# A change to a kernel

A Trainium2 kernel in raw Bass for eight cores. Each change is traced through the code before it is run; then its result is given, and at the end why.

## The inputs

From the reference program:

~~~python
D_MODEL = 1024
BATCH = 8
SEQ = 2048
DEPTH = 1
DEC_BATCH = 128
DEC_SEQ = 1
PAST_LEN = 16384
ATTN_HEADS = 8
ATTN_KV_HEADS = 2
ATTN_HEAD_DIM = 64
WINDOW = 128
ATTN_BLOCK = 128
REL_BUCKETS = 32
REL_MAX_DIST = 128
RET_HEADS = 4
RET_DK = 128
RET_DV = 128
RET_CHUNK = 128
ROPE_BASE = 10000.0
D_FF = 2816
LN_EPS = 1e-5
GN_EPS = 1e-6
ALPHA = (2.0 * DEPTH) ** 0.25
BETA = (8.0 * DEPTH) ** -0.25
ATTN_Q = ATTN_HEADS * ATTN_HEAD_DIM
ATTN_KV = ATTN_KV_HEADS * ATTN_HEAD_DIM
RET_QK = RET_HEADS * RET_DK
RET_V = RET_HEADS * RET_DV
IN_COLS = ATTN_Q + 2 * ATTN_KV + 2 * RET_QK + 2 * RET_V + 2 * D_MODEL
def setup_inputs(seed: int = 0) -> dict:
    key = jax.random.key(seed)
    ks = jax.random.split(key, 24)
    f32 = jnp.float32
    def nrm(k, shape, scale):
        return jax.random.normal(k, shape, f32) * scale
    return {
        "x_prompt": nrm(ks[0], (BATCH, SEQ, D_MODEL), 1.0),
        "x_sample": nrm(ks[1], (DEC_BATCH, DEC_SEQ, D_MODEL), 1.0),
        "cache_k_win": nrm(ks[2], (DEPTH, DEC_BATCH, WINDOW, ATTN_KV_HEADS, ATTN_HEAD_DIM), 1.0),
        "cache_v_win": nrm(ks[3], (DEPTH, DEC_BATCH, WINDOW, ATTN_KV_HEADS, ATTN_HEAD_DIM), 1.0),
        "state_ret": nrm(ks[4], (DEPTH, DEC_BATCH, RET_HEADS, RET_DK, RET_DV), 0.3),
        "rel_bias": nrm(ks[5], (REL_BUCKETS, ATTN_HEADS), 0.5),
        "w_in": nrm(ks[6], (DEPTH, D_MODEL, IN_COLS), D_MODEL ** -0.5),
        "attn_sinks": nrm(ks[7], (DEPTH, ATTN_HEADS), 0.5),
        "w_attn_out": nrm(ks[8], (DEPTH, ATTN_Q, D_MODEL), BETA * ATTN_Q ** -0.5),
        "w_ret_out": nrm(ks[9], (DEPTH, RET_V, D_MODEL), BETA * RET_V ** -0.5),
        "w_o": nrm(ks[10], (DEPTH, D_MODEL, D_MODEL), BETA * D_MODEL ** -0.5),
        "ffn1_w_up": nrm(ks[11], (DEPTH, D_MODEL, 2 * D_FF), D_MODEL ** -0.5),
        "ffn1_w_down": nrm(ks[12], (DEPTH, D_FF, D_MODEL), BETA * D_FF ** -0.5),
        "ffn2_w_up": nrm(ks[13], (DEPTH, D_MODEL, 2 * D_FF), D_MODEL ** -0.5),
        "ffn2_w_down": nrm(ks[14], (DEPTH, D_FF, D_MODEL), BETA * D_FF ** -0.5),
        "ln1_g": 1.0 + nrm(ks[15], (DEPTH, D_MODEL), 0.01),
        "ln1_b": nrm(ks[16], (DEPTH, D_MODEL), 0.01),
        "ln2_g": 1.0 + nrm(ks[17], (DEPTH, D_MODEL), 0.01),
        "ln2_b": nrm(ks[18], (DEPTH, D_MODEL), 0.01),
        "ln3_g": 1.0 + nrm(ks[19], (DEPTH, D_MODEL), 0.01),
        "ln3_b": nrm(ks[20], (DEPTH, D_MODEL), 0.01),
    }
~~~

## The kernel

This version passes the check below. Parts that the changes do not touch are left out, as marked.

~~~python
import numpy as np
from contextlib import ExitStack
import concourse.bass as bass
import concourse.mybir as mybir
from concourse.bass_utils import run_bass_kernel_spmd
F32 = mybir.dt.float32
BF16 = mybir.dt.bfloat16
AF = mybir.ActivationFunctionType
ALU = mybir.AluOpType
AX = mybir.AxisListType
NCORES = 8
D = 1024
SEQ = 2048
DFF = 2816
NJ = DFF // 128
NP2 = NJ // 2
NW = 6
NS = 16
SMP = 8
NCOL = 16 + 8 * 128
PAST = 16384
ALPHA = 2.0 ** 0.25
LNC = 0.5 / ALPHA
LNE = 1e-5 / (ALPHA * ALPHA)
# ... lines 25 to 28 left out
GAMMAS = [1.0 - 2.0 ** (-5.0 - h) for h in range(4)]
# ... lines 30 to 77 left out
        self.bank = {}
# ... lines 79 to 89 left out
def place(t):
    return (NS, 0) if t == SMP else (128, 16 + 128 * t)
def tiles_of(blk, st):
    return [SMP] * ((blk, st) in ((0, "f1"), (1, "m"), (1, "f2"))) + [0, 1, 2, 3, 4, 5, 6, 7]
def groups_of(blk, st):
    return [(0, 272, [SMP, 0, 1]) if SMP in tiles_of(blk, st) else (16, 256, [0, 1]), (272, 384, [2, 3, 4]), (656, 384, [5, 6, 7])]
def group_with(t):
    return 0 if t in (SMP, 0, 1) else (1 if t < 5 else 2)
FF = ("f1", "f2")
def up_units(blk, which):
    if (blk, which) == (0, 0):
        first = [(0, 0), (1, 0), (0, 1), (1, 1), (2, 0), (2, 1), (0, 2), (1, 2), (2, 2)]
# ... lines 102 to 108 stand in the diff
def slot_of(which, j):
    return (j + 3 * which) % NW
def ln_list():
    out = []
    for blk in range(2):
        out += [(blk, st, t) for st in ("f1", "m", "f2") for t in tiles_of(blk, st)]
    return out
LNS = ln_list()
LN_AT = {k: i for i, k in enumerate(LNS)}
def lo_of(blk, t):
    return 128 if blk == 0 and t == 0 else 0
# ... lines 120 to 127 stand in the diff
    def din(name, shape):
        return nc.dram_tensor(name, list(shape), F32, kind="ExternalInput").ap()
# ... lines 130 to 163 left out
    with ExitStack() as es:
# ... lines 165 to 169 left out
        def mark(name, *key):
            return sem(name), C.tick(name, *key)
        def landed(name, *key):
            return sem(name), C.tick(name, *key, by=16)
        def done(name, *key):
            return sem(name), C.upto(name, *key)
        ps = es.enter_context(nc.psum_tensor("ps", [128, 8, 512], F32))
# ... lines 177 to 190 left out
        A = Region(SB_BASE, SB_END)
        hTg = [A.alloc([128, 8, n], BF16, "hT") for col, n, tl in groups_of(0, "f1")]
        lg_t = A.alloc([128, D], F32, "lg")
        lb_t = A.alloc([128, D], F32, "lb")
        hx = [A.alloc([128, D], F32, "hx") for _ in range(3)]
# ... lines 196 to 209 left out
        stL = [A.alloc([128, 2, 6], F32, "stL") for _ in range(2)]
        mvL = [A.alloc([128, 8], F32, "mvL") for _ in range(2)]
# ... lines 212 to 218 left out
        qkT32 = A.alloc([128, 8, NS], F32, "qkT32")
        oTs = A.alloc([128, 4, NS], F32, "oTs")
        orTs = A.alloc([128, 8, NS], BF16, "orTs")
        gxS = A.alloc([128, 4, 128], F32, "gxS")
# ... lines 223 to 237 left out
        R = Region(a0, b0)
# ... lines 239 to 243 left out
        qs = [R.alloc([128, 4, 128], F32, "qs") for _ in range(2)]
        tB = R.alloc([128, 4, 128], F32, "tB")
        qaT = R.alloc([128, 2, 4, 384], BF16, "qaT")
        R = Region(b0, u0)
# ... lines 248 to 251 left out
        gx = [R.alloc([128, 4, 128], F32, "gx") for _ in range(2)]
# ... lines 253 to 259 left out
        R = Region(b0 + 34816, u0)
        qsS = [R.alloc([128, 4, 128], F32, "qsS") for _ in range(2)]
# ... lines 262 to 266 left out
        vr32 = at(s0, [128, 512], F32, "vr32")
# ... lines 268 to 271 left out
        R = Region(c0_, s0)
        Sp = [R.alloc([128, 4, 128], F32, "Sp") for _ in range(6)]
        vbc = [R.alloc([128, 4, 128], F32, "vbc") for _ in range(6)]
# ... lines 275 to 282 left out
        def heads(buf, P=128):
            return buf[0:P].rearrange("p h d -> p (h d)")
        def bank2(b, P):
            return ps[0:P, b:b + 2, :].rearrange("p a b -> p (a b)")
        def quads(b, P=128, n=128):
# ... lines 288 to 292 left out
        def hT(kc, col, n):
            g = 0 if col < 272 else (1 if col < 656 else 2)
            o = col - (0, 272, 656)[g]
            return hTg[g][:, kc, o:o + n]
# ... lines 297 to 300 left out
        def _(e):
            held = {}
            turn = {}
            ALL = (0, 1, 2, 3, 4, 5, 6, 7)
# ... lines 305 to 308 left out
            def take(key, freed, banks=ALL):
                i = turn.get(banks, 0)
                turn[banks] = i + 1
                b = banks[i % len(banks)]
                if b in held:
                    e.wait_ge(*done(*held[b]))
                held[b] = freed
                C.bank[key] = b
                return b
# ... lines 318 to 322 left out
            def tr_hT(n):
                t = LNS[n][2]
                P, col = place(t)
# ... lines 326 to 330 left out
            def up_unit(blk, which, u):
                j, g = up_units(blk, which)[u]
                col, n, tl = groups_of(blk, FF[which])[g]
# ... lines 334 to 340 left out
            def down(blk, which, t):
                P, col = place(t)
                n = LN_AT[(blk, FF[which], t)]
                us = [u for u, (j, g) in enumerate(up_units(blk, which)) if g == group_with(t)]
                e.wait_ge(*done("act", blk, which, us[-1]))
                if t == SMP:
                    b = take(("ln", n), ("ln_res", n))
                    for j in range(NJ):
                        for c in range(4):
                            ins = e.matmul(ps[32 * c:32 * c + NS, b, 0:256], lhsT=actT[:, j, 0:NS], rhs=wdn[:, j, c * 256:(c + 1) * 256],
                                           start=(j == 0), stop=(j == NJ - 1))
                    ins.then_inc(*mark("ln_in", n))
                    return
                b = take_pair(("ln", n), ("ln_res", n))
                for dh in range(2):
# ... lines 356 to 361 stand in the diff
                e.wait_ge(*done("d_wqa" if c < 4 else "d_wkv", blk))
                if c == 0:
                    e.wait_ge(*done("hT", LN_AT[(blk, "f1", tl[-1])]))
                b = take(("qk", blk, g, c), ("qk_ev", blk, g, c), SEVEN)
                for kc in range(8):
                    wq = wqa[:, kc, c * 128:(c + 1) * 128] if c < 4 else wkv[:, kc, 0:128]
                    ins = e.matmul(ps[:, b, 0:n], lhsT=wq, rhs=hT(kc, col, n), start=(kc == 0), stop=(kc == 7))
                ins.then_inc(*mark("qk", blk, g, c))
            def project(blk, t, name, w, lo, n, freed):
                P, col = place(t)
                e.wait_ge(*done("d_" + w, blk))
# ... lines 373 to 378 stand in the diff
            def p_qr(blk, t):
                project(blk, t, "qr", "wqr", 0, 512, ("qs", blk, t, 0))
            def p_kr(blk, t):
                project(blk, t, "kr", "wkr", 0, 512, ("qs", blk, t, 1))
            def p_vr(blk, t):
                project(blk, t, "vr", "wvr", 0, 512, ("vr32",) if t == SMP else ("vsc", blk, t))
# ... lines 385 to 440 left out
            def ret_out(blk, t):
                first = blk == 0 and t == 0
# ... lines 443 to 498 left out
            def smp_slot(s):
# ... lines 500 to 505 left out
                if s == 4:
# ... lines 507 to 527 stand in the diff
                        ins = e.transpose(out=b[:, h * 128:h * 128 + NS], in_=rgS[0:NS, h, :], identity=idb[0:NS, 0:NS])
                    ins.then_inc(*mark("ortr", 0, SMP))
# ... lines 530 to 542 left out
            def chunk(blk, g, f):
                col, n, tl = groups_of(blk, "m")[g]
# ... lines 545 to 556 left out
            def out_proj(blk, t):
                P, col = place(t)
# ... lines 559 to 584 left out
            for blk in range(2):
                tl = tiles_of(blk, "f1")
                f1 = [LN_AT[(blk, "f1", t)] for t in tl]
                units = up_units(blk, 0)
                for u, (j, g) in enumerate(units):
# ... lines 590 to 595 stand in the diff
                        b = take(("su", q), ("su_cp", q))
                        e.matmul(ps[:, b, :], lhsT=cst[:, C_J:C_J + 128], rhs=G[:, 2 * q:2 * q + 2, :].rearrange("p a b -> p (a b)"),
                                 start=True, stop=True).then_inc(*mark("su_mm", q))
                e.wait_ge(*done("d_wdn", blk, 0, NP2 - 1))
                for i, t in enumerate(tl):
                    down(blk, 0, t)
# ... lines 602 to 658 left out
                l4, l5, l6, l7 = [LN_AT[(blk, "m", t)] for t in (4, 5, 6, 7)]
# ... lines 660 to 665 left out
                tr_hT(l4)
                units = up_units(blk, 1)
# ... lines 668 to 686 stand in the diff
                P = place(LNS[n][2])[0]
                e.wait_ge(*done("ln_h", n))
                if n >= 2 and ("tr", n - 2) in C.at:
                    e.wait_ge(*done("tr", n - 2))
                e.copy(out=hb[n % 2][0:P], in_=hx[n % 3][0:P]).then_inc(*mark("hb", n))
            def ev_hT(n):
                P, col = place(LNS[n][2])
                e.wait_ge(*done("tr", n))
                e.copy(out=hT(slice(0, 8), col, P),
                       in_=half(C.bank.get(("tr", n), 0)).rearrange("p (a b) -> p a b", b=128)[:, :, 0:P]).then_inc(*mark("hT", n))
            def silu(blk, which, u):
# ... lines 698 to 701 left out
                e.activation(out=sg[u % 2][:, 0:n], in_=ps[:, C.bank.get(("up", blk, which, u, 0), 0), 0:n],
                             func=AF.Silu).then_inc(*mark("silu", blk, which, u))
            def ev_qs(blk, t, i):
                P = place(t)[0]
                name = "qr" if i == 0 else "kr"
# ... lines 707 to 714 stand in the diff
                    e.wait_ge(*done("ri", blk, t - 2))
                e.copy(out=qkT[t % 2][:].rearrange("p a b -> p (a b)"), in_=half(C.bank.get(("qkT", blk, t), 0))).then_inc(*mark("qkT", blk, t))
# ... lines 717 to 734 left out
            def ev_va(blk, t):
# ... lines 736 to 738 left out
                if t == SMP:
                    e.copy(out=kvout[0:P, :], in_=ps[0:P, b, 0:256]).then_inc(*mark("kvout", 0))
                    e.copy(out=kvb[0:P, :], in_=ps[0:P, b, 0:256]).then_inc(*mark("kvb"))
                elif blk == 1 and t == 7:
                    e.copy(out=va[:, t + 1, :], in_=ps[:, b, 128:256]).then_inc(*mark("va", blk, t))
                    e.copy(out=kvout[:], in_=ps[:, b, 0:256]).then_inc(*mark("kvout", 1))
# ... lines 745 to 756 stand in the diff
                e.wait_ge(*done("gn_sh", blk, t))
                if t != SMP and t > 0:
                    e.wait_ge(*done("rg", blk, t - 1))
                for h in range(4):
                    ins = e.activation(out=(onS if t == SMP else on)[0:P, h, :], in_=ps[0:P, b, h * 128:(h + 1) * 128], func=AF.Identity,
                                       scale=mvG[0:P, h, 3:4], bias=mvG[0:P, h, 4:5])
                ins.then_inc(*mark("gn", blk, t))
            def ev_orT(blk, t):
                P, col = place(t)
                e.wait_ge(*done("ortr", blk, t))
                b = half(C.bank.get(("orT", blk, t), 0))
                if t == SMP:
                    e.copy(out=orTs[:, 4:8, :], in_=b.rearrange("p (a b) -> p a b", b=128)[:, 0:4, 0:NS]).then_inc(*mark("orT", blk, t))
                    return
                e.copy(out=orT[:, :, col:col + P], in_=b.rearrange("p (a b) -> p a b", b=128)).then_inc(*mark("orT", blk, t))
# ... lines 772 to 774 left out
            def smp_slot(s):
                if s == 1:
                    e.wait_ge(*done("s_qktr"))
                    e.copy(out=qkT32[:].rearrange("p a b -> p (a b)"), in_=ps[:, C.bank.get(("s_qkT",), 0), 0:128]).then_inc(*mark("s_qkT"))
                    e.wait_ge(*done("d_KT", 0))
                    e.wait_ge(*done("qk_ev", 0, 0, 4))
                    e.copy(out=KT[:, :, 0], in_=kaT[:, 0:NS]).then_inc(*mark("s_kT"))
                if s == 3:
                    e.wait_ge(*done("s_negm"))
                    e.activation(out=p_s[:], in_=ps[:, C.bank.get(("s_eT",), 0), 0:128], func=AF.Exp, bias=smS[:, 1:2],
                                 accum_out=smS[:, 2:3]).then_inc(*mark("s_exp"))
                    e.activation(out=smS[:, 3:4], in_=sinkp[:], func=AF.Exp, bias=smS[:, 1:2]).then_inc(*mark("s_sink"))
                if s == 4:
                    e.wait_ge(*done("s_ptr"))
                    e.copy(out=pT_s[:].rearrange("p b h -> p (b h)"), in_=half(C.bank.get(("s_pT",), 0))[:, 0:128]).then_inc(*mark("s_pT"))
# ... lines 790 to 804 stand in the diff
                    ev_PT(blk, 7, 1)
                if f == 1:
                    ev_Sb(blk, 7)
                    tanh_gr(blk, 7)
                    ev_orT(blk, 6)
                    group_out(blk, 7)
# ... lines 811 to 814 left out
            def tanh_gate(blk, g, f, k):
# ... lines 816 to 820 left out
                e.activation(out=th[f % 2][k][:, 0:n], in_=ps[:, C.bank.get(("pb", blk, g, f, 2 * k), 0), 0:n], func=AF.Tanh,
                             scale=0.5).then_inc(*mark("th%d" % k, blk, g, f))
            e.wait_ge(*done("d_cst"))
            e.copy(out=idb[:], in_=ident).then_inc(*mark("idb"))
            e.wait_ge(*done("su_mm", "tt"))
            e.copy(out=TTs[:], in_=ps[0:8, C.bank.get(("su", "tt"), 0), 0:128]).then_inc(*mark("su_cp", "tt"))
            e.wait_ge(*done("su_mm", "bias"))
            e.copy(out=bias_s[:], in_=ps[:, C.bank.get(("su", "bias"), 0), 0:8]).then_inc(*mark("su_cp", "bias"))
            for blk in range(2):
                tl = tiles_of(blk, "f1")
# ... lines 831 to 836 stand in the diff
                        e.copy(out=BT[:, 2 * q:2 * q + 2, :].rearrange("p a b -> p (a b)"), in_=ps[:, C.bank.get(("su", q), 0), :]).then_inc(*mark("su_cp", q))
                for i, t in enumerate(tl):
                    if i >= 2:
                        ev_hT(f1[i - 2])
                    cast_hb(f1[i])
                ev_qs(blk, 0, 0)
                ev_qs(blk, 0, 1)
                ev_hT(f1[-2])
# ... lines 845 to 851 stand in the diff
                    ev_qs(0, SMP, 1)
                ev_qs(blk, 1, 0)
# ... lines 854 to 898 left out
                l4, l5, l6, l7 = [LN_AT[(blk, "m", t)] for t in (4, 5, 6, 7)]
                cast_hb(l4)
                late.append(l4)
                for n in late[:-1]:
                    ev_hT(n)
                late = [l4]
# ... lines 905 to 929 stand in the diff
                h = hx[n % 3][0:P]
                e.wait_ge(*done("d_hx%d" % (n % 3), n))
                e.wait_ge(*done("ln_in", n))
                if t == SMP:
                    for c in range(4):
                        q = hx[n % 3][0:P, c * 256:(c + 1) * 256]
                        ins = e.scalar_tensor_tensor(out=q, in0=ps[32 * c:32 * c + P, C.bank.get(("ln", n), 0), 0:256], scalar=LNC, in1=q,
                                                     op0=ALU.mult, op1=ALU.add)
                    ins.then_inc(*mark("ln_res", n))
                else:
                    e.scalar_tensor_tensor(out=h, in0=bank2(C.bank.get(("ln", n), 0), P), scalar=LNC, in1=h, op0=ALU.mult,
                                           op1=ALU.add).then_inc(*mark("ln_res", n))
            def normalize(n):
                blk, st, t = LNS[n]
                P = place(t)[0]
                h, sl, mv = hx[n % 3][0:P], stL[n % 2], mvL[n % 2]
                e.wait_ge(*done("ln_res", n))
                for a in range(2):
                    e.bn_stats(out=sl[0:P, a, :], in_=hx[n % 3][0:P, a * 512:(a + 1) * 512]).then_inc(*mark("dve"))
                own()
                e.bn_aggr(out=mv[0:P, 0:2], in_=sl[0:P].rearrange("p a b -> p (a b)")).then_inc(*mark("dve"))
                own()
                e.wait_ge(*done("d_ln", blk, st))
                e.tensor_scalar(out=mv[0:P, 2:3], in0=mv[0:P, 1:2], scalar1=LNE, scalar2=None, op0=ALU.add).then_inc(*mark("ln_var", n))
                e.scalar_tensor_tensor(out=h, in0=h, scalar=mv[0:P, 0:1], in1=lg_t[0:P], op0=ALU.subtract, op1=ALU.mult).then_inc(*mark("dve"))
                own()
                e.wait_ge(*done("ln_pow", n))
                e.scalar_tensor_tensor(out=h, in0=h, scalar=mv[0:P, 3:4], in1=lb_t[0:P], op0=ALU.mult, op1=ALU.add).then_inc(*mark("ln_h", n))
            def gate_up(blk, which, u):
                j, g = up_units(blk, which)[u]
                col, n, tl = groups_of(blk, FF[which])[g]
# ... lines 961 to 964 left out
            def ev_qk(blk, g, c):
                col, n, tl = groups_of(blk, "f1")[g]
# ... lines 967 to 1013 left out
            def group_stats(blk, t):
                P = place(t)[0]
                e.wait_ge(*done("ri", blk, t))
                if t == SMP:
                    e.wait_ge(*done("gn", blk, 7))
                if t != SMP and t > 0:
                    e.wait_ge(*done("gn", blk, t - 1))
                b = C.bank.get(("ri", blk, t), 0)
                for h in range(4):
                    e.bn_stats(out=stG[0:P, h, :], in_=ps[0:P, b, h * 128:(h + 1) * 128]).then_inc(*mark("dve"))
                own()
                for h in range(4):
                    e.bn_aggr(out=mvG[0:P, h, 0:2], in_=stG[0:P, h, :]).then_inc(*mark("dve"))
                own()
                if t == SMP:
                    e.tensor_scalar(out=mvG[0:P, :, 2:3], in0=mvG[0:P, :, 1:2], scalar1=4.0, scalar2=4.0 * GN_EPS, op0=ALU.mult,
                                    op1=ALU.add).then_inc(*mark("gn_var", blk, t))
                else:
                    e.scalar_tensor_tensor(out=mvG[0:P, :, 2:3], in0=mvG[0:P, :, 1:2], scalar=4.0, in1=cst[0:P, C_EPS:C_EPS + 4].unsqueeze(2),
                                           op0=ALU.mult, op1=ALU.add).then_inc(*mark("gn_var", blk, t))
            def group_shift(blk, t):
                P = place(t)[0]
                e.wait_ge(*done("gn_pow", blk, t))
                e.scalar_tensor_tensor(out=mvG[0:P, :, 4:5], in0=mvG[0:P, :, 0:1], scalar=-1.0, in1=mvG[0:P, :, 3:4], op0=ALU.mult,
                                       op1=ALU.mult).then_inc(*mark("gn_sh", blk, t))
            def scale_v(blk, t):
                e.wait_ge(*done("pj_vr", blk, t))
                if t >= 2:
                    e.wait_ge(*done("ru", blk, t - 2))
# ... lines 1043 to 1053 stand in the diff
                    e.wait_ge(*done("Sb", blk, t - 1))
                e.tensor_tensor(out=heads(Sst), in0=ps[:, C.bank.get(("ru", blk, t), 0), :], in1=heads(Sst), op=ALU.add).then_inc(*mark("dve"))
                own()
                e.tensor_tensor(out=Sst[:], in0=Sst[:], in1=cst[:, C_GC:C_GC + 4].unsqueeze(2).to_broadcast([128, 4, 128]),
                                op=ALU.mult).then_inc(*mark("Sst", blk, t))
            def smp_slot(s):
                if s == 2:
                    for g in range(2):
                        e.wait_ge(*done("s_sc%d" % g))
                        e.tensor_tensor(out=e_s[:, :, g * 4:(g + 1) * 4], in0=ps[:, C.bank.get(("s_sc", g), 0), 0:64].rearrange("p (b h) -> p b h", h=4),
                                        in1=bias_s[:, g * 4:(g + 1) * 4].unsqueeze(1).to_broadcast([128, NS, 4]), op=ALU.add).then_inc(*mark("s_e", g))
                if s == 3:
                    e.wait_ge(*done("s_etr"))
                    e.wait_ge(*done("d_sinkp"))
                    e.tensor_reduce(out=smS[:, 0:1], in_=ps[:, C.bank.get(("s_eT",), 0), 0:128], axis=AX.X, op=ALU.max).then_inc(*mark("dve"))
                    own()
                    e.tensor_scalar(out=smS[:, 1:2], in0=smS[:, 0:1], scalar1=sinkp[:], scalar2=-1.0, op0=ALU.max, op1=ALU.mult).then_inc(*mark("s_negm"))
                    e.wait_ge(*done("s_sink"))
                    e.tensor_tensor(out=smS[:, 4:5], in0=smS[:, 2:3], in1=smS[:, 3:4], op=ALU.add).then_inc(*mark("dve"))
                    own()
# ... lines 1074 to 1090 stand in the diff
                    group_stats(blk, 7)
                if f == 1:
                    group_shift(blk, 7)
# ... lines 1094 to 1097 left out
            def merge(blk, g, f, k):
# ... lines 1099 to 1102 left out
                e.scalar_tensor_tensor(out=t_, in0=t_, scalar=1.0, in1=ps[:, C.bank.get(("pb", blk, g, f, 2 * k + 1), 0), 0:n],
                                       op0=ALU.add, op1=ALU.mult).then_inc(*mark("m%d" % k, blk, g, f))
            e.memset(Sst[:], 0.0)
            e.memset(Lsb[:], MASKV).then_inc(*mark("dve"))
            own()
            e.wait_ge(*done("su_cp", "tt"))
            e.tensor_copy(out=Lsb[:, 128:256], in_=TTs[:]).then_inc(*mark("lsb"))
            for blk in range(2):
# ... lines 1111 to 1116 stand in the diff
                    e.wait_ge(*done("d_sinks"))
                    e.tensor_scalar(out=nsinkb[:], in0=sinkb[:], scalar1=-1.0, scalar2=None, op0=ALU.mult).then_inc(*mark("dve"))
                e.tensor_copy(out=Ssc[:, :, 256:257], in_=sinkb[:].unsqueeze(2)).then_inc(*mark("dve"))
                own()
# ... lines 1121 to 1149 left out
                for g in range(3):
                    back = groups_of(blk, "m")[g - 1][2] if g > 0 else []
                    for f in range(8):
                        merge(blk, g, f, 0)
                        merge(blk, g, f, 1)
                        if g == 0:
                            tail(f, blk)
# ... lines 1157 to 1172 stand in the diff
            def load_up(blk, which, j):
                if j >= NW:
                    e.wait_ge(*done("up", blk, which, last_unit(blk, which, j - NW), 1))
                k = slot_of(which, j)
                e.dma_start(out=wup[k][:].rearrange("p a b c -> p (a b c)"), in_=wup_d[which][j]).then_inc(*landed("d_wup%d" % k, blk, which, j))
            def load_dn(blk, which, q):
                e.dma_start(out=wdn[:, 2 * q:2 * q + 2, :].rearrange("p a b -> p (a b)"), in_=wdn_d[which][q]).then_inc(*landed("d_wdn", blk, which, q))
            def load_x(blk, g):
                col, n, tl = groups_of(blk, "f1")[g]
                if n < hTg[g].shape[2]:
                    e.dma_start(out=hT(slice(0, 8), col, n), in_=xt[blk][g].rearrange("p (a b) -> p a b", a=8)).then_inc(*landed("d_x%d" % g, blk))
# ... lines 1184 to 1212 left out
            def gate_out(blk, t):
                P = place(t)[0]
                e.wait_ge(*done("gn", blk, t))
                e.wait_ge(*done("gx", blk, t))
                if t == SMP:
                    e.tensor_tensor(out=rgS[0:P], in0=onS[0:P], in1=gxS[0:P], op=ALU.mult).then_inc(*mark("rg", blk, t))
                    return
                if t > 0:
                    e.wait_ge(*done("ortr", blk, t - 1))
                e.tensor_tensor(out=rg[:], in0=on[:], in1=gx[t % 2][:], op=ALU.mult).then_inc(*mark("rg", blk, t))
            def smp_kv(x):
                e.wait_ge(*done("d_vbc%d" % (x % 6), x))
                e.wait_ge(*done("d_Sp%d" % (x % 6), x))
                e.tensor_tensor(out=vbc[x % 6][:], in0=vbc[x % 6][:], in1=qkT32[:, 4:8, x].unsqueeze(2).to_broadcast([128, 4, 128]),
                                op=ALU.mult).then_inc(*mark("s_kv", x))
# ... lines 1228 to 1233 left out
            def inv_ln(n):
                P, mv = place(LNS[n][2])[0], mvL[n % 2]
                e.wait_ge(*done("ln_var", n))
                e.tensor_tensor(out=mv[0:P, 3:4], in0=mv[0:P, 2:3], in1=mhalf[0:P], op=ALU.pow).then_inc(*mark("ln_pow", n))
            def inv_gn(blk, t):
                P = place(t)[0]
                e.wait_ge(*done("gn_var", blk, t))
                e.tensor_tensor(out=mvG[0:P, :, 3:4], in0=mvG[0:P, :, 2:3], in1=mhalf[0:P].unsqueeze(1).to_broadcast([P, 4, 1]),
                                op=ALU.pow).then_inc(*mark("gn_pow", blk, t))
# ... lines 1243 to 1248 left out
            for j in range(3, NW):
                load_up(0, 0, j)
            for blk in range(2):
                tl = tiles_of(blk, "f1")
# ... lines 1253 to 1263 stand in the diff
                load_in("wqr", wqr, wr_d["wqr"], blk)
                load_in("wkr", wkr, wr_d["wkr"], blk)
# ... lines 1266 to 1325 left out
                for j in range(NW, NJ + NW):
                    if j < NJ:
# ... lines 1328 to 1338 stand in the diff
                    load_up(1, 0, 1)
                    load_x(1, 1)
                    load_up(1, 0, 2)
# ... lines 1342 to 1348 stand in the diff
            def source(n):
                blk, st, t = LNS[n]
                if st == "f1":
                    return xs if t == SMP else rows(xp, blk, t)
                return rows(h1_d if st == "m" else h2_d, blk, t)
            def target(n):
                blk, st, t = LNS[n]
                if st == "f2":
                    return ys if t == SMP else rows(yp, blk, t)
                return rows(h1_d if st == "f1" else h2_d, blk, t)
            def load_h(n):
                blk, st, t = LNS[n]
                P = place(t)[0]
                if st != "f1":
                    m = LN_AT[(0 if t == SMP and st == "m" else blk, "f1" if st == "m" else "m", t)]
                    e.wait_ge(*done("d_st%d" % (m % 3), m))
# ... lines 1365 to 1370 stand in the diff
                    e.wait_ge(*done("d_st%d" % (n % 3), n))
                    if LNS[n][1] != "f2":
                        e.wait_ge(*done("hb", n))
                    load_h(n + 3)
            def load_ln(i, blk, st):
                e.dma_start(out=lg_t[:], in_=lng[i].partition_broadcast(128)).then_inc(*landed("d_ln", blk, st))
                e.dma_start(out=lb_t[:], in_=lnb[i].partition_broadcast(128)).then_inc(*landed("d_ln", blk, st))
            def load_rot(ri):
                blk, t = ROTS[ri]
                t = 16 if t == SMP else blk * 8 + t
                e.dma_start(out=rot[ri % 2][:], in_=consts_d[:, NC1 + t * 192:NC1 + (t + 1) * 192]).then_inc(*landed("d_rot%d" % (ri % 2), ri))
# ... lines 1382 to 1385 left out
            def smp_store(x):
                e.wait_ge(*done("s_Sn", x))
                e.dma_start(out=ss_out[x], in_=Sp[x % 6][:].rearrange("p h d -> p (h d)")).then_inc(*landed("d_ss%d" % (x % 6), x))
                if x + 6 < NS:
                    smp_load_v(x + 6)
                if x > 0 and x + 5 < NS:
                    e.wait_ge(*done("d_ss%d" % ((x - 1) % 6), x - 1))
                    e.wait_ge(*done("s_so", x - 1))
                    smp_load(x + 5)
# ... lines 1395 to 1409 left out
            for blk in range(2):
# ... lines 1411 to 1442 left out
                if blk == 1:
                    e.wait_ge(*done("kvout", 1))
                    e.dma_start(out=kwp, in_=kvout[:, 0:128]).then_inc(*landed("d_kvo", 1))
                    e.dma_start(out=vwp, in_=kvout[:, 128:256]).then_inc(*landed("d_kvo", 1))
                    e.wait_ge(*done("Sst", 1, 7))
                    e.dma_start(out=sp_out, in_=Sst[:].rearrange("p h d -> p (h d)")).then_inc(*landed("d_out"))
                for t in tiles_of(blk, "m"):
                    put_h(LN_AT[(blk, "m", t)])
                load_ln(2, blk, "f2")
                if blk == 0:
                    e.wait_ge(*done("d_vscr"))
                    e.wait_ge(*done("pb", 0, 2, 7, 3))
                    e.wait_ge(*done("pj_gr", 0, SMP))
# ... lines 1456 to 1464 stand in the diff
            for i in range(3):
                e.wait_ge(sem("d_st%d" % i), C.total["d_st%d" % i])
            for i in range(6):
                e.wait_ge(sem("d_ss%d" % i), C.total["d_ss%d" % i])
# ... lines 1469 to 1497 left out
    for blk in range(2):
        for g, (col, n, tl) in enumerate(groups_of(blk, "f1")):
            m["xt%d%d" % (blk, g)] = by_rows(cols[:, 1024 * blk + col:1024 * blk + col + n])
    return m
def kernel(x_prompt, x_sample, cache_k_win, cache_v_win, state_ret, rel_bias, w_in, attn_sinks,
# ... lines 1503 to 1516 left out
    for c in range(NCORES):
        m = dict(shared)
        sl = slice(c * NS, (c + 1) * NS)
# ... lines 1520 to 1529 left out
    R = list(res.results)
# ... lines 1531 to 1539 left out
~~~

## The check

Each version is built for the chip and then run in the instruction-level simulator with its race detector on. The run must end, and the outputs must be finite and agree with the reference within bounds. A version can fail by a data race, a semaphore race, a deadlock, NaN or inf, wrong values, a read of memory that it has not written, or a refusal by the build. The simulator fills memory that was never written with NaN and refuses most reads of bytes that still belong to an earlier tile.

## Change 1, to the kernel above

~~~diff
--- before.py
+++ after.py
@@ -102,7 +102,7 @@
     elif which == 0:
         first = [(j, g) for g in range(3) for j in range(3)]
     else:
-        first = [(j, g) for g in range(2) for j in range(3)] + [(3, 0), (3, 1), (0, 2), (1, 2), (2, 2), (3, 2)]
+        first = [(j, g) for g in range(2) for j in range(3)] + [(3, 0), (3, 1), (4, 0), (4, 1)] + [(j, 2) for j in range(5)]
     return first + [(j, g) for j in range(1 + max(j for j, g in first), NJ) for g in range(3)]
 def last_unit(blk, which, j):
     return max(i for i, u in enumerate(up_units(blk, which)) if u[0] == j)
@@ -120,8 +120,10 @@
 ROTS = [(0, 0), (0, 1), (0, SMP)] + [(0, t) for t in range(2, 8)] + [(1, t) for t in range(8)]
 ROT_AT = {k: i for i, k in enumerate(ROTS)}
 QK_AT = {0: ((1, 0), (1, 1), (1, 2)), 1: ((1, 3), (1, 4)), 2: ((2, 0), (2, 1)), 3: ((2, 2), (2, 3)), 4: ((2, 4),)}
-SMP_AT = {9 + 3 * x: x for x in range(NS)}
-SMP_END = 60
+NSU = 8
+SMP_AT = {13 + 7 * x: x for x in range(NSU)}
+KV_AT = {(5 + 7 * x) // 3: x for x in range(NSU)}
+SMP_END = 3
 def emit(C):
     C.start()
     nc = bass.Bass("TRN2", target_bir_lowering=False)
@@ -356,6 +358,8 @@
                     for j in range(NJ):
                         ins = e.matmul(ps[0:P, b + dh, :], lhsT=actT[:, j, col:col + P], rhs=wdn[:, j, dh * 512:(dh + 1) * 512],
                                        start=(j == 0), stop=(j == NJ - 1))
+                    if dh == 0 and n == len(LNS) - 1:
+                        ins.then_inc(*mark("ln_in0", n))
                 ins.then_inc(*mark("ln_in", n))
             def qk(blk, g, c):
                 col, n, tl = groups_of(blk, "f1")[g]
@@ -373,6 +377,13 @@
                 e.wait_ge(*done("hT", LN_AT[(blk, "f1", t)]))
                 wt = {"wqr": wqr, "wkr": wkr, "wvr": wvr, "wgr": wgr, "wkv": wkv}[w]
                 b = take((name, blk, t), freed, tail_banks[0])
+                if t == SMP and n == 512:
+                    for kc in range(8):
+                        for h in range(4):
+                            ins = e.matmul(ps[32 * h:32 * h + NS, b, 0:128], lhsT=hT(kc, col, P), rhs=wt[:, kc, h * 128:(h + 1) * 128],
+                                           start=(kc == 0), stop=(kc == 7))
+                    ins.then_inc(*mark("pj_" + name, blk, t))
+                    return
                 for kc in range(8):
                     ins = e.matmul(ps[0:P, b, 0:n], lhsT=hT(kc, col, P), rhs=wt[:, kc, lo:lo + n], start=(kc == 0), stop=(kc == 7))
                 ins.then_inc(*mark("pj_" + name, blk, t))
@@ -507,21 +518,20 @@
                     smp_tr_p()
                 if s == 5:
                     smp_pv()
-            def smp_unit(u):
-                if u - 1 in SMP_AT:
-                    x = SMP_AT[u - 1]
-                    e.wait_ge(*done("s_Sn", x))
-                    b = take(("s_so", x), ("s_oT", x))
-                    for h in range(4):
-                        ins = e.matmul(ps[:, b, h:h + 1], lhsT=Sp[x % 6][:, h, :], rhs=qkT32[:, h, x:x + 1], start=True, stop=True)
-                    ins.then_inc(*mark("s_so", x))
+            def smp_state(x):
+                e.wait_ge(*done("s_Sn", x))
+                b = take(("s_so", x), ("s_oT", x))
+                for h in range(4):
+                    ins = e.matmul(ps[:, b, h:h + 1], lhsT=Sp[x % 6][:, h, :], rhs=qkT32[:, h, x:x + 1], start=True, stop=True)
+                ins.then_inc(*mark("s_so", x))
+            def smp_end(u):
                 if u == SMP_END:
                     e.wait_ge(*done("s_oT", NS - 1))
                     b = take(("ri", 0, SMP), ("gn", 0, SMP))
                     for h in range(4):
                         ins = e.transpose(out=ps[0:NS, b, h * 128:(h + 1) * 128], in_=oTs[:, h, :], identity=ident)
                     ins.then_inc(*mark("ri", 0, SMP))
-                if u == SMP_END + 4:
+                if u == SMP_END + 10:
                     e.wait_ge(*done("rg", 0, SMP))
                     b = half(take(("orT", 0, SMP), ("orT", 0, SMP)))
                     for h in range(4):
@@ -590,6 +600,8 @@
                     if j == 0:
                         e.wait_ge(*done("d_x%d" % g, blk))
                     up_unit(blk, 0, u)
+                    if blk == 1:
+                        smp_end(u)
                 if blk == 0:
                     e.wait_ge(*done("d_G"))
                     for q in range(4):
@@ -668,19 +680,21 @@
                 for u, (j, g) in enumerate(units):
                     if u == 2:
                         tr_hT(l5)
-                    if u == 5:
+                    if u == 6:
                         tr_hT(l6)
-                    if u == 8:
+                    if u == 10:
                         tr_hT(l7)
                     if j == 0:
                         for t in groups_of(blk, "f2")[g][2]:
                             e.wait_ge(*done("hT", LN_AT[(blk, "m", t)]))
                     up_unit(blk, 1, u)
+                    if blk == 0 and u - 1 in SMP_AT:
+                        smp_state(SMP_AT[u - 1])
+                e.wait_ge(*done("d_wdn", blk, 1, NP2 - 1))
+                for i, t in enumerate(tiles_of(blk, "f2")):
+                    down(blk, 1, t)
                     if blk == 0:
-                        smp_unit(u)
-                e.wait_ge(*done("d_wdn", blk, 1, NP2 - 1))
-                for t in tiles_of(blk, "f2"):
-                    down(blk, 1, t)
+                        smp_state(NSU + i)
         @block.scalar
         def _(e):
             def cast_hb(n):
@@ -707,8 +721,14 @@
                 e.wait_ge(*done("pj_" + name, blk, t))
                 if t != SMP and t > 0:
                     e.wait_ge(*done("rot", blk, t - 1, i))
-                e.activation(out=heads((qsS if t == SMP else qs)[i], P), in_=ps[0:P, C.bank.get((name, blk, t), 0), :], func=AF.Identity,
-                             scale=(128.0 ** -0.5 if t == SMP and i == 1 else 1.0)).then_inc(*mark("qs", blk, t, i))
+                b = C.bank.get((name, blk, t), 0)
+                if t == SMP:
+                    for h in range(4):
+                        ins = e.activation(out=qsS[i][0:NS, h, :], in_=ps[32 * h:32 * h + NS, b, 0:128], func=AF.Identity,
+                                           scale=(128.0 ** -0.5 if i == 1 else 1.0))
+                    ins.then_inc(*mark("qs", blk, t, i))
+                    return
+                e.activation(out=heads(qs[i]), in_=ps[:, b, :], func=AF.Identity, scale=1.0).then_inc(*mark("qs", blk, t, i))
             def ev_qkT(blk, t):
                 e.wait_ge(*done("qktr", blk, t))
                 if t >= 2:
@@ -745,12 +765,16 @@
                 else:
                     e.copy(out=va[:, t + 1, :], in_=ps[:, b, 0:128]).then_inc(*mark("va", blk, t))
             def tanh_gr(blk, t):
-                P = place(t)[0]
+                b = C.bank.get(("gr", blk, t), 0)
                 e.wait_ge(*done("pj_gr", blk, t))
-                if t != SMP and t >= 2:
+                if t == SMP:
+                    for h in range(4):
+                        ins = e.activation(out=gxS[0:NS, h, :], in_=ps[32 * h:32 * h + NS, b, 0:128], func=AF.Tanh, scale=0.5)
+                    ins.then_inc(*mark("tgr", blk, t))
+                    return
+                if t >= 2:
                     e.wait_ge(*done("rg", blk, t - 2))
-                e.activation(out=heads(gxS if t == SMP else gx[t % 2], P), in_=ps[0:P, C.bank.get(("gr", blk, t), 0), :], func=AF.Tanh,
-                             scale=0.5).then_inc(*mark("tgr", blk, t))
+                e.activation(out=heads(gx[t % 2]), in_=ps[:, b, :], func=AF.Tanh, scale=0.5).then_inc(*mark("tgr", blk, t))
             def group_out(blk, t):
                 P = place(t)[0]
                 b = C.bank.get(("ri", blk, t), 0)
@@ -790,15 +814,9 @@
                 if s == 5:
                     e.wait_ge(*done("s_pv"))
                     e.copy(out=orTs[:, 0:4, :], in_=ps[:, C.bank.get(("s_pv",), 0), 0:64].rearrange("p (b h) -> p h b", h=4)).then_inc(*mark("s_oaT"))
-            def smp_unit(u):
-                if u - 1 in SMP_AT:
-                    x = SMP_AT[u - 1]
-                    e.wait_ge(*done("s_so", x))
-                    e.copy(out=oTs[:, :, x], in_=ps[:, C.bank.get(("s_so", x), 0), 0:4]).then_inc(*mark("s_oT", x))
-                if u == SMP_END + 1:
-                    group_out(0, SMP)
-                if u == SMP_END + 4:
-                    ev_orT(0, SMP)
+            def ev_state(x):
+                e.wait_ge(*done("s_so", x))
+                e.copy(out=oTs[:, :, x], in_=ps[:, C.bank.get(("s_so", x), 0), 0:4]).then_inc(*mark("s_oT", x))
             def tail(f, blk):
                 if f == 0:
                     ev_PT(blk, 7, 0)
@@ -831,6 +849,10 @@
                 f1 = [LN_AT[(blk, "f1", t)] for t in tl]
                 for u, (j, g) in enumerate(up_units(blk, 0)):
                     silu(blk, 0, u)
+                    if blk == 1 and u == SMP_END + 3:
+                        group_out(0, SMP)
+                    if blk == 1 and u == SMP_END + 10:
+                        ev_orT(0, SMP)
                 if blk == 0:
                     for q in range(4):
                         e.wait_ge(*done("su_mm", q))
@@ -845,7 +867,9 @@
                 if blk == 0:
                     ev_va(0, SMP)
                     e.wait_ge(*done("pj_vr", 0, SMP))
-                    e.copy(out=vr32[0:NS, :], in_=ps[0:NS, C.bank.get(("vr", 0, SMP), 0), :]).then_inc(*mark("vr32"))
+                    for h in range(4):
+                        ins = e.copy(out=vr32[0:NS, h * 128:(h + 1) * 128], in_=ps[32 * h:32 * h + NS, C.bank.get(("vr", 0, SMP), 0), 0:128])
+                    ins.then_inc(*mark("vr32"))
                 ev_va(blk, 0)
                 if blk == 0:
                     ev_qs(0, SMP, 0)
@@ -905,25 +929,55 @@
                 cast_hb(l5)
                 ev_hT(l4)
                 for u, (j, g) in enumerate(up_units(blk, 1)):
-                    if u == 2:
-                        cast_hb(l6)
                     if u == 3:
                         ev_hT(l5)
-                    if u == 5:
+                    if u == 4:
+                        cast_hb(l6)
+                    if u == 6:
                         ev_hT(l6)
+                    if u == 7:
                         cast_hb(l7)
-                    if u == 8:
+                    if u == 10:
                         ev_hT(l7)
                     silu(blk, 1, u)
-                    if blk == 0:
-                        smp_unit(u)
+                    if blk == 0 and u - 1 in SMP_AT:
+                        ev_state(SMP_AT[u - 1])
+                if blk == 0:
+                    for x in range(NSU, NS):
+                        ev_state(x)
         @block.vector
         def _(e):
             def own():
                 e.wait_ge(sem("dve"), max(C.total.get("dve", 0), 1))
             def layer_norm(n):
+                if n == len(LNS) - 1:
+                    last_norm(n)
+                    return
                 add_residual(n)
                 normalize(n)
+            def last_norm(n):
+                blk, st, t = LNS[n]
+                b, sl, mv = C.bank.get(("ln", n), 0), stL[n % 2], mvL[n % 2]
+                h = [hx[n % 3][:, a * 512:(a + 1) * 512] for a in range(2)]
+                e.wait_ge(*done("d_hx%d" % (n % 3), n))
+                for a in range(2):
+                    e.wait_ge(*done("ln_in0" if a == 0 else "ln_in", n))
+                    e.scalar_tensor_tensor(out=h[a], in0=ps[:, b + a, :], scalar=LNC, in1=h[a], op0=ALU.mult, op1=ALU.add).then_inc(*mark("dve"))
+                    own()
+                    e.bn_stats(out=sl[:, a, :], in_=h[a]).then_inc(*mark("dve"))
+                own()
+                e.bn_aggr(out=mv[:, 0:2], in_=sl[:].rearrange("p a b -> p (a b)")).then_inc(*mark("dve"))
+                own()
+                e.wait_ge(*done("d_ln", blk, st))
+                e.tensor_scalar(out=mv[:, 2:3], in0=mv[:, 1:2], scalar1=LNE, scalar2=None, op0=ALU.add).then_inc(*mark("ln_var", n))
+                for a in range(2):
+                    e.scalar_tensor_tensor(out=h[a], in0=h[a], scalar=mv[:, 0:1], in1=lg_t[:, a * 512:(a + 1) * 512], op0=ALU.subtract,
+                                           op1=ALU.mult).then_inc(*mark("dve"))
+                own()
+                e.wait_ge(*done("ln_pow", n))
+                for a in range(2):
+                    e.scalar_tensor_tensor(out=h[a], in0=h[a], scalar=mv[:, 3:4], in1=lb_t[:, a * 512:(a + 1) * 512], op0=ALU.mult,
+                                           op1=ALU.add).then_inc(*mark("ln_h%d" % a, n))
             def add_residual(n):
                 blk, st, t = LNS[n]
                 P = place(t)[0]
@@ -1043,11 +1097,16 @@
                 e.tensor_tensor(out=vsc[t % 2][:], in0=quads(C.bank.get(("vr", blk, t), 0)),
                                 in1=cst[:, C_DK:C_DK + 4].unsqueeze(2).to_broadcast([128, 4, 128]), op=ALU.mult).then_inc(*mark("vsc", blk, t))
             def gate_r(blk, t):
-                P = place(t)[0]
+                b = C.bank.get(("gr", blk, t), 0)
                 e.wait_ge(*done("tgr", blk, t))
-                buf = gxS if t == SMP else gx[t % 2]
-                e.scalar_tensor_tensor(out=heads(buf, P), in0=heads(buf, P), scalar=1.0,
-                                       in1=ps[0:P, C.bank.get(("gr", blk, t), 0), :], op0=ALU.add, op1=ALU.mult).then_inc(*mark("gx", blk, t))
+                if t == SMP:
+                    for h in range(4):
+                        ins = e.scalar_tensor_tensor(out=gxS[0:NS, h, :], in0=gxS[0:NS, h, :], scalar=1.0,
+                                                     in1=ps[32 * h:32 * h + NS, b, 0:128], op0=ALU.add, op1=ALU.mult)
+                    ins.then_inc(*mark("gx", blk, t))
+                    return
+                e.scalar_tensor_tensor(out=heads(gx[t % 2]), in0=heads(gx[t % 2]), scalar=1.0,
+                                       in1=ps[:, b, :], op0=ALU.add, op1=ALU.mult).then_inc(*mark("gx", blk, t))
             def state(blk, t):
                 e.wait_ge(*done("ru", blk, t))
                 if t > 0:
@@ -1074,17 +1133,12 @@
                     e.reciprocal(out=smS[:, 5:6], in_=smS[:, 4:5]).then_inc(*mark("dve"))
                     own()
                     e.tensor_scalar(out=p_s[:], in0=p_s[:], scalar1=smS[:, 5:6], scalar2=None, op0=ALU.mult).then_inc(*mark("s_np"))
-            def smp_unit(u):
-                if u in SMP_AT:
-                    x = SMP_AT[u]
-                    e.wait_ge(*done("s_kv", x))
-                    for h in range(4):
-                        ins = e.scalar_tensor_tensor(out=Sp[x % 6][:, h, :], in0=Sp[x % 6][:, h, :], scalar=float(GAMMAS[h]),
-                                                     in1=vbc[x % 6][:, h, :], op0=ALU.mult, op1=ALU.add)
-                    ins.then_inc(*mark("s_Sn", x))
-                if u == SMP_END:
-                    group_stats(0, SMP)
-                    group_shift(0, SMP)
+            def smp_new(x):
+                e.wait_ge(*done("s_kv", x))
+                for h in range(4):
+                    ins = e.scalar_tensor_tensor(out=Sp[x % 6][:, h, :], in0=Sp[x % 6][:, h, :], scalar=float(GAMMAS[h]),
+                                                 in1=vbc[x % 6][:, h, :], op0=ALU.mult, op1=ALU.add)
+                ins.then_inc(*mark("s_Sn", x))
             def tail(f, blk):
                 if f == 0:
                     state(blk, 7)
@@ -1111,6 +1165,10 @@
                 tl = tiles_of(blk, "f1")
                 for u in range(len(up_units(blk, 0))):
                     gate_up(blk, 0, u)
+                    if blk == 1 and u == SMP_END + 1:
+                        group_stats(0, SMP)
+                    if blk == 1 and u == SMP_END + 2:
+                        group_shift(0, SMP)
                 for t in tl:
                     layer_norm(LN_AT[(blk, "f1", t)])
                 if blk == 0:
@@ -1157,16 +1215,19 @@
                         if f in (1, 4, 7) and f // 3 < len(back):
                             layer_norm(LN_AT[(blk, "m", back[f // 3])])
                 layer_norm(LN_AT[(blk, "m", 5)])
-                layer_norm(LN_AT[(blk, "m", 6)])
+                add_residual(LN_AT[(blk, "m", 6)])
+                add_residual(LN_AT[(blk, "m", 7)])
                 for u in range(len(up_units(blk, 1))):
-                    if u == 0:
-                        add_residual(LN_AT[(blk, "m", 7)])
-                    if u == 3:
+                    if u == 2:
+                        normalize(LN_AT[(blk, "m", 6)])
+                    if u == 5:
                         normalize(LN_AT[(blk, "m", 7)])
                     gate_up(blk, 1, u)
+                    if blk == 0 and u in SMP_AT:
+                        smp_new(SMP_AT[u])
+                for i, t in enumerate(tiles_of(blk, "f2")):
                     if blk == 0:
-                        smp_unit(u)
-                for t in tiles_of(blk, "f2"):
+                        smp_new(NSU + i)
                     layer_norm(LN_AT[(blk, "f2", t)])
         @block.gpsimd
         def _(e):
@@ -1253,11 +1314,18 @@
                 for j in range(NW, NJ):
                     if blk == 1 and j == NW:
                         e.wait_ge(*done("ln_in", LN_AT[(0, "f2", 7)]))
+                    if blk == 1 and j == NW:
+                        inv_gn(0, SMP)
+                    if blk == 1 and j == NW + 1:
+                        gate_out(0, SMP)
                     load_up(blk, 0, j)
                     if j - NW < NP2:
                         load_dn(blk, 0, j - NW)
                 if blk == 0:
                     e.wait_ge(*done("su_mm", 3))
+                else:
+                    for x in range(NS - 6, NS):
+                        e.wait_ge(*done("d_ss%d" % (x % 6), x))
                 load_in("wqa", wqa, wqa_d, blk)
                 load_in("wkv", wkv, wkv_d, blk)
                 e.wait_ge(*done("up", blk, 0, len(up_units(blk, 0)) - 1, 1))
@@ -1328,11 +1396,9 @@
                         load_up(blk, 1, j)
                     if j - NW < NP2:
                         load_dn(blk, 1, j - NW)
-                    if blk == 0 and 1 <= j - NW <= NS:
-                        smp_kv(j - NW - 1)
+                    if blk == 0 and j - NW in KV_AT:
+                        smp_kv(KV_AT[j - NW])
                 if blk == 0:
-                    inv_gn(0, SMP)
-                    gate_out(0, SMP)
                     e.wait_ge(*done("up", 0, 1, len(up_units(0, 1)) - 1, 1))
                     load_x(1, 0)
                     load_up(1, 0, 0)
@@ -1342,7 +1408,9 @@
                     load_x(1, 2)
                     for j in range(3, NW):
                         load_up(1, 0, j)
-                for t in tiles_of(blk, "f2"):
+                for i, t in enumerate(tiles_of(blk, "f2")):
+                    if blk == 0:
+                        smp_kv(NSU + i)
                     inv_ln(LN_AT[(blk, "f2", t)])
         @block.sync
         def _(e):
@@ -1365,6 +1433,11 @@
                 e.dma_start(out=hx[n % 3][0:P], in_=source(n)).then_inc(*landed("d_hx%d" % (n % 3), n))
             def put_h(n):
                 P = place(LNS[n][2])[0]
+                if n == len(LNS) - 1:
+                    for a in range(2):
+                        e.wait_ge(*done("ln_h%d" % a, n))
+                        e.dma_start(out=target(n)[:, a * 512:(a + 1) * 512], in_=hx[n % 3][:, a * 512:(a + 1) * 512]).then_inc(*landed("d_st%d" % (n % 3), n))
+                    return
                 e.wait_ge(*done("ln_h", n))
                 e.dma_start(out=target(n), in_=hx[n % 3][0:P]).then_inc(*landed("d_st%d" % (n % 3), n))
                 if n + 3 < len(LNS):
@@ -1456,9 +1529,11 @@
                     for x in range(6):
                         smp_load(x)
                         smp_load_v(x)
-                    for x in range(NS):
+                    for x in range(NSU):
                         smp_store(x)
-                for t in tiles_of(blk, "f2"):
+                for i, t in enumerate(tiles_of(blk, "f2")):
+                    if blk == 0:
+                        smp_store(NSU + i)
                     put_h(LN_AT[(blk, "f2", t)])
             e.wait_ge(sem("d_out"), C.total["d_out"])
             e.wait_ge(sem("d_kvo"), C.total["d_kvo"])
~~~

### Trace

1. Hunks in order.
 - `up_units`: new order for f2.
 - Constants: `NSU = 8`, `SMP_AT` at 13+7x, `KV_AT`, `SMP_END = 3`.
 - `down`: `ln_in0` on the last n. `project`: four column tiles for SMP with n 512.
 - PE: `smp_state`, `smp_end`, later `tr_hT`, states inside the f2 down loop.
 - ACT: four-part reads for qs, tanh and vr32; `ev_state`; moved casts and group_out.
 - DVE: `last_norm`, four-part `gate_r`, `smp_new`, group_stats in blk 1, normalize at u 2 and 5.
 - Pool: moved `smp_kv`, `inv_gn`, `gate_out`; new `d_ss` waits.
 - SP: last store in halves; stores 8..15 interleaved with `put_h`.

2. Does `up_units` still list each unit once? For f2: j 0..2 on g0, j 0..2 on g1, then (3,0),(3,1),(4,0),(4,1), then g2 for j 0..4. That is 15 units, and the rest starts at j=5, three per j: 66 in all. `last_unit(k)` is 10+k for k<5, else 3k+2. Slots are `NW`=6 and j reaches 4 before the regular part, so the initial loads cover it.

3. Transposes against unit order. Unit 3 is (0,1), needing tiles 2,3,4; `tr_hT(l4)` is before the loop. Unit 10 is (0,2), needing 5,6,7. PE runs `tr_hT(l5)` at 2, l6 at 6, l7 at 10 before the hT wait. ACT runs `ev_hT(l5)` at 3, `cast_hb(l6)` at 4, `ev_hT(l6)` at 6, `cast_hb(l7)` at 7, `ev_hT(l7)` at 10 before `silu(10)`. DVE normalizes l6 before `gate_up(2)` and l7 before `gate_up(5)`. Each wait points to an earlier unit, or to a line earlier in the same unit. `cast_hb(l7)` waits on the l5 transpose, issued at u=2. The Pool lines holding `inv_ln(l6)` and `inv_ln(l7)` are left out; normalizing l7 needs units 0..4, still j ≤ 2, as units 0..2 did before.

4. `add_residual` of m7 now precedes `normalize` of m6. They use different `hx` slots (n%3) and different stL/mvL slots (n%2), and `ln_res` ticks remain 6 then 7. The load into m7's hx follows `put_h(m4)`, which needs `hb` of l4, cast before the loop.

5. SMP projection. Outputs `ps[32 * h:32 * h + NS, b, 0:128]` lie in four quadrants of one bank, accumulated interleaved over kc. Does the start flag of h=1 clear the bits of h=0? The Trainium skill's PSUM page makes the zero region bank × written quadrants and says groups in different quadrants are independent. All contract over 128 rows, so there are no different row tiles. `lo` is ignored; qr, kr and vr pass 0, while the gr call is left out.

6. Readers of those banks: qs, vr32 and tgr on ACT, `gate_r` on DVE after tgr. Every one uses 32h..32h+15, columns 0:128, exactly what was written. `gate_r` has one SBUF and one PSUM input, so the two-SBUF-input quadrant rule does not bite. The sample residual already reads `ps[32 * c:32 * c + P` into partition 0 on DVE; the new ACT reads shift the same way at 32-aligned starts. Marks sit on the last of four instructions in a FIFO queue. Freed keys (`qs`, `vr32`) are still ticked; the scale for i==1 is kept.

7. State x=0..7 timing. `SMP_AT` = 13,20,...,62; `KV_AT` = 1,4,6,8,11,13,15,18, all distinct and below the 22 trips. x=0: `smp_kv(0)` follows `load_up(7)`, which waits unit 11; DVE `smp_new(0)` follows `gate_up(13)`; PE `smp_state(0)` follows unit 14; ACT follows `silu(14)`. Its SP loads follow `put_h(m7)`, which needs `hb` at ACT u=7: earlier. Middle, x=6: k=15, after unit 47; Sp 6 comes from `smp_store(1)` after `s_so` 0. x=7: k=18, no `load_up` left behind it; DVE 62, PE 63, ACT 63, below 66.

8. States 8..15. `tiles_of(0,"f2")` has 8 tiles, so NSU+i is 8..15. Pool: kv(8+i), inv_ln(i). DVE: new(8+i), layer_norm(i). PE: down(i), state(8+i). SP: store(8+i), put_h(i). Can these form a cycle? store(9) waits `s_so` 8, which needs down(0) and `s_Sn` 8. Down(0) needs acts and wdn only. kv(14) needs vbc from store(8) and Sp from store(9); both precede put_h(1), while kv(14) is at i=6. kv(15) needs Sp from store(10), at i=2. layer_norm(3) needs the hx load in put_h(0). If `smp_state(8+i)` takes a bank of down(i), it waits `ln_res` i, whose inputs are ready. ACT runs `ev_state(8..15)` straight after its loop, freeing banks. No cycle.

9. Sp and vbc now live into the start of blk 1. What overwrites them? Pool waits `d_ss` for x=10..15, slots 4,5,0..3, before `load_in("wqa"`. That covers store reads, and vbc through `s_Sn`. The PE reads of `smp_state(15)` precede blk-1 units on PE, and `load_up(1,0,6)` already waited `up` of such a unit; the PE page says MATMULs complete in program order. Other aliases of that region are in left-out lines. Slot semaphores: `smp_store(x)` for x=5..10 waited `d_ss` x-1, so stores 10..15 have no older increment outstanding on their semaphore.

10. SMP end in blk 1. PE u=3: waits `s_oT` 15, transposes into ("ri",0,SMP). DVE u=4: stats. Pool j=6: `inv_gn` before `load_up(6)`, so it waits only on unit 3 and DVE unit 4. DVE u=5: shift. ACT u=6: group_out. Pool j=7: `gate_out`, after `load_up(6)` which waits last unit of j=0, index 6. PE u=13: transpose of rgS. ACT u=13: ev_orT. Bank trap: the ri bank comes round eight takes later, at unit 7's second take; it waits `gn`, fed by silu(6) and shift at 5. That resolves. Tick order of ri, gn_var, gn and rg is still (0,7), SMP, (1,0). oTs, orTs and gxS are in region A; the places of onS and rgS are left out.

11. `last_norm`: n is (1,f2,7), P=128. `ln_in0` follows bank b's final matmul; DVE reads bank b while PE writes b+1, different banks. Each half is followed by `own()` before `bn_stats`, and `own()` precedes `bn_aggr`, the use of mv, and the second pass. `ln_var` is ticked for `inv_ln`, and `ln_pow` is awaited. `ln_res` and `ln_h` are not ticked for this n: does anybody wait? The pair's freed key would be used only by a later take, and PE has none; `put_h` waits `ln_h0` and `ln_h1`. Two stores share `d_st`, but only the closing total is waited, so the page's warning on partial counts is met.

12. Leftovers: the `smp_unit` calls and the old inv_gn and gate_out are removed on every engine together, each with its replacement. No buffer was added; three semaphores are new.

13. Weighing: no printed line yields a fault. The riskiest new access is the longer life of Sp/vbc against the blk-1 weight loads, closed by `e.wait_ge(*done("d_ss%d" % (x % 6), x))` together with PE order. Unseen aliasing of onS/rgS and the Pool order of `inv_ln` remain as residual risk; were there a fault, a race would be likeliest. The forecast is a pass.

Verdict before the run: it passes the check (chance of passing: 82 in 100).

### Result

The version passed the check. It also gave the right result on a Trainium2 chip.

## Why change 1 passed

A near version deadlocked:

~~~text
DeadlockException: Deadlock detected!
simulate(): machine quiescent with 5 timeline(s) still parked — deadlock:
  Core 0: PE waits for DVE, DVE waits for PL, PL waits for PE.
  Core 0: PE is stuck at I-4732 (EventSemaphore, just before kernel.py:524): s_Sn (Sem190) is 0 and must be >= 1. DVE I-15170 (TensorScalarPtr, kernel.py:1138) would add 1, but comes 4 instructions after I-15166, where DVE is stuck; 15 more instructions would add to it.
[cut]
~~~

From that version to this one:

~~~diff
--- before.py
+++ after.py
@@ -122,6 +122,7 @@
 QK_AT = {0: ((1, 0), (1, 1), (1, 2)), 1: ((1, 3), (1, 4)), 2: ((2, 0), (2, 1)), 3: ((2, 2), (2, 3)), 4: ((2, 4),)}
 NSU = 8
-SMP_AT = {9 + 7 * x: x for x in range(NSU)}
-SMP_END = 6
+SMP_AT = {13 + 7 * x: x for x in range(NSU)}
+KV_AT = {(5 + 7 * x) // 3: x for x in range(NSU)}
+SMP_END = 3
 def emit(C):
     C.start()
@@ -849,5 +850,5 @@
                 for u, (j, g) in enumerate(up_units(blk, 0)):
                     silu(blk, 0, u)
-                    if blk == 1 and u == SMP_END + 5:
+                    if blk == 1 and u == SMP_END + 3:
                         group_out(0, SMP)
                     if blk == 1 and u == SMP_END + 10:
@@ -1167,5 +1168,5 @@
                     if blk == 1 and u == SMP_END + 1:
                         group_stats(0, SMP)
-                    if blk == 1 and u == SMP_END + 4:
+                    if blk == 1 and u == SMP_END + 2:
                         group_shift(0, SMP)
                 for t in tl:
@@ -1314,7 +1315,7 @@
                     if blk == 1 and j == NW:
                         e.wait_ge(*done("ln_in", LN_AT[(0, "f2", 7)]))
-                    if blk == 1 and j == NW + 2:
+                    if blk == 1 and j == NW:
                         inv_gn(0, SMP)
-                    if blk == 1 and j == NW + 4:
+                    if blk == 1 and j == NW + 1:
                         gate_out(0, SMP)
                     load_up(blk, 0, j)
@@ -1396,6 +1397,6 @@
                     if j - NW < NP2:
                         load_dn(blk, 1, j - NW)
-                    if blk == 0 and (j - NW) % 7 in (1, 3, 5) and (j - NW) // 7 * 3 + (j - NW) % 7 // 2 < NSU:
-                        smp_kv((j - NW) // 7 * 3 + (j - NW) % 7 // 2)
+                    if blk == 0 and j - NW in KV_AT:
+                        smp_kv(KV_AT[j - NW])
                 if blk == 0:
                     e.wait_ge(*done("up", 0, 1, len(up_units(0, 1)) - 1, 1))
~~~

The place most easily broken is the ring PE, DVE, Pool around a sample state. The code's queue order decides it. Pool reaches `smp_kv(0)` in the trip j - NW = 1, after `load_up(blk, 1, 7)`, and that waits for `last_unit` of j = 1. In the new f2 order (1, 2) is unit 11.

The line that keeps it right is `SMP_AT = {13 + 7 * x: x for x in range(NSU)}`. DVE takes `smp_new(0)` after `gate_up` 13 and PE takes `smp_state(0)` after unit 14, so unit 11 is already issued.

In the near version `9 + 7 * x` put `smp_new(0)` at u = 9 and `smp_state(0)` right after unit 10. PE then waits for `s_Sn`, DVE for `s_kv`, and Pool for unit 11, which stands behind PE's wait. The message prints this ring by its engines, with `s_Sn` at 0; the waits for `s_kv` and for unit 11 are read from the code, since the rest of the message is cut. I-15170 is four instructions after the stuck I-15166, which fits the fourth `scalar_tensor_tensor` behind the `s_kv` wait.

The old Pool formula also put x = 0 at trip 1, so for x = 0 the start value 13 is what differs. `KV_AT` spaces the later ones: x = 1 at trip 4 waits for unit 14, while its PE state comes after unit 21.

The trace in hindsight. The forecast was right. Step 7 decided it: `load_up(7)` waits unit 11, DVE works at 13, PE after unit 14; recounted, these hold, as do the eight `KV_AT` trips. 

Step 10's bank count rests on left-out lines, since the takes in `up_unit` are not printed. Step 9 leaves other aliases of the Sp region open, and step 10 the places of onS and rgS; the result reports no fault from either. Step 3 left the Pool place of `inv_ln` for l6 and l7 unseen; the run ended, so no deadlock arose there. The chip run gave the right result as well.

To carry over. When per-unit side work is moved in a kernel with in-order queues, compute for the first item which matmul unit the producing engine's preceding weight load waits for. Check that the consumer's wait on PE stands after that unit.
